# A change to a kernel

A Trainium2 kernel in raw Bass. Each change is traced through the code before it is run; then its result is given, and at the end why.

## The inputs

From the reference program:

~~~python
D_MODEL = 1024
BATCH = 1
SEQ = 1024
DEPTH = 1
D_MIX = D_MODEL
D_SGU = D_MIX // 2
SGU_GROUPS = 4
SGU_GROUP_DIM = D_SGU // SGU_GROUPS
CHUNK = 128
N_HEADS = 8
HEAD_DIM = (D_MIX - D_SGU) // N_HEADS
N_KV_HEADS = 2
GQA_GROUP = N_HEADS // N_KV_HEADS
ROT_DIM = HEAD_DIM // 4
ROPE_THETA = 500000.0
IDX_HEADS = 8
IDX_DIM = 64
TOPK_MAX = 256
Q_BLOCK = 128
D_FF = 4 * D_MODEL
EPS = 1e-6
COL_SIZES = (D_SGU, D_SGU,
             N_HEADS * HEAD_DIM,
             N_KV_HEADS * HEAD_DIM,
             N_KV_HEADS * HEAD_DIM,
             IDX_HEADS * IDX_DIM,
             IDX_DIM,
             IDX_HEADS)
D_IN = sum(COL_SIZES)
_first_inputs = first_inputs
_narrow_inputs = first_inputs
RWKV_WIDTH = D_MODEL // 2
RWKV_HEAD = 64
RWKV_HEADS = RWKV_WIDTH // RWKV_HEAD
DECAY_LORA = 64
AAA_LORA = 64
GATE_LORA = 128
LNX_EPS = 64e-5
DECAY_SCALE = math.exp(-0.5)
SSM_WIDTH = D_MODEL // 2
SSM_GROUP = 16
SSM_GROUPS = SSM_WIDTH // SSM_GROUP
SSM_STATE = 64
def setup_inputs(seed=0):
    out = dict(first_inputs(seed))
    for name, value in second_inputs(seed + 1).items():
        if name != "x":
            out[name + "_2"] = value
    return out
def setup_inputs(seed=0):
    import zlib
    import numpy as np
    out = dict(_drawn_inputs(seed))
    spreads = {}
    factors = {}
    for name, (base, spread) in spreads.items():
        noise = np.random.default_rng([zlib.crc32(name.encode()), seed]).standard_normal(out[name].shape)
        drawn = base * np.exp(spread * noise) if base else spread * noise
        out[name] = __import__('jax').numpy.asarray(drawn.astype(out[name].dtype))
    for name, factor in factors.items():
        out[name] = (out[name] * factor).astype(out[name].dtype)
    return out
~~~

## The kernel

This version passes the check below. Parts that the changes do not touch are left out, as marked.

~~~python
from contextlib import ExitStack
import numpy as np
import concourse.bass as bass
from concourse import mybir
P = 128
S = 1024
D = 1024
HALF = 512
KT = D // P
NT = S // P
D_SGU = 512
HEADS = 8
# ... lines 13 to 17 left out
WT = W2 // P
CH = 64
SHIFT_TILES = 14
GATE_TILES = 16
SSM_TILES = 16
RING = 4
# ... lines 24 to 37 left out
COLS = [
# ... lines 39 to 44 left out
COL_AT = {}
_n = 0
for _name, _k in COLS:
    COL_AT[_name] = (_n, _k)
# ... lines 49 to 59 left out
class Signal:
    def __init__(self, nc, ctx, name):
        self.sem = nc.alloc_semaphore(name) if ctx is None else ctx.enter_context(nc.semaphore(name))
# ... lines 63 to 66 left out
    def __init__(self, of, base, every=1):
        self.sem, self.of, self.base, self.every = of.sem, of, base, every
    def at(self, count):
        return self.of.n + self.base + self.every * count
class Core:
    def __init__(self, nc, ctx, dram):
        self.nc, self.ctx, self.dram = nc, ctx, dram
        self.names, self.shared, self.passing = {}, {}, None
        self.ring_order, self.ring_turn = [], 0
        self.psum = ctx.enter_context(nc.psum_tensor("psum", [P, 8, HALF], F32))
        self.ring = self.sbuf(ctx, "weight_ring", [P, RING, KT * P])
        self.cols = self.sbuf(ctx, "cols", [P, N_COLS])
# ... lines 79 to 81 left out
        self.setup = self.flag("setup_loaded")
        self.slab_loaded = [self.flag(f"slab_loaded_{i}") for i in range(RING)]
        self.slab_used = self.flag("slab_used")
        self.slab_high = self.flag("slab_high")
        self.slab_split = self.flag("slab_split")
        self.tile_high = self.flag("tile_high")
        self.tile_split = self.flag("tile_split")
        self.part_free = self.flag("part_free")
        self.acc_free = self.flag("acc_free")
        self.posted = self.flag("posted")
# ... lines 92 to 102 left out
        self.load_done = self.flag("load_done")
        self.store_done = self.flag("store_done")
    def sbuf(self, ctx, name, shape, dt=F32):
        n = self.names[name] = self.names.get(name, 0) + 1
        return ctx.enter_context(self.nc.sbuf_tensor(name if n == 1 else f"{name}_{n}", shape, dt))
    def turn_of_ring(self):
        turn, self.ring_turn = self.ring_turn, self.ring_turn + 1
        return 0 < turn < len(self.ring_order), (self.ring_order + [None])[min(turn + 1, len(self.ring_order))]
# ... lines 111 to 114 left out
    def pair(self, ctx, name, shape):
        return [self.sbuf(ctx, name + part, shape, F32R)[:] for part in ("_high", "_low")]
    def shared_flag(self, name):
        if name not in self.shared:
            self.shared[name] = Signal(self.nc, self.ctx, name)
        return self.shared[name]
    def flag(self, name):
        if self.passing is None:
            return Signal(self.nc, self.ctx, name)
        self.passing.append(Signal(self.nc, None, name))
        return self.passing[-1]
    def stay_busy(self, pe, bank, times):
        for _ in range(times):
            pe.matmul(self.psum[:, bank, 0:P], self.const("ident"), self.const("ident"), start=True, stop=True)
# ... lines 129 to 132 left out
    def col(self, name, t=0, n=1):
        at = COL_AT[name][0] + t
        return self.cols[:, at:at + n]
    def const(self, name):
        at, n = CONST_AT[name]
        return self.consts[:, at:at + n]
class Chain:
    def __init__(self, eng, of):
        self.eng, self.of, self.n = eng, of, of.n
    def step(self, ins):
        ins.then_inc(self.of.sem, 1)
        self.n += 1
        return self.n
    def wait(self, n=None):
        self.eng.wait_ge(self.of.sem, self.n if n is None else n)
    def __call__(self, ins):
        self.step(ins)
        self.wait()
def load_setup(nc, K):
    with nc.Block() as block:
        @block.sync
        def _(sp):
            sp.dma_start(K.cols[:], K.dram["cols"]).then_inc(K.setup.sem, 16)
            sp.dma_start(K.consts[:], K.dram["consts"]).then_inc(K.setup.sem, 16)
            sp.wait_ge(K.setup.sem, 32)
        @block.tensor
        def _(pe):
            pe.sem_inc(K.slab_used.sem, RING)
        @block.scalar
        def _(act):
            act.sem_inc(K.acc_free.sem, 2)
            act.sem_inc(K.posted.sem, 2)
    K.setup.n = 32
def split(dve, chain, x, high, low):
    sem, value = chain
    dve.tensor_copy(high, x).then_inc(sem, 1)
    dve.wait_ge(sem, value)
    return dve.tensor_tensor(out=low, in0=x, in1=high.bitcast(F32), op=ALU.subtract)
def round_tile(act, K, k, x, high):
    act.activation(high[:, k, :], x[:, k, :], ACT.Copy).then_inc(K.tile_high.sem, 1)
def rest_of_tile(dve, K, high0, k, x, high, low):
# ... lines 174 to 182 stand in the diff
    weights, cols = after
    for last in range(total - RING, total):
# ... lines 185 to 335 stand in the diff
    with ExitStack() as ctx:
        sq = K.sbuf(ctx, "squares", [P, 2, S])
        odd = K.sbuf(ctx, "odd_squares", [P, S])
        root = K.sbuf(ctx, "root", [P, S])
        pairs = tiles // 2
        odd0, pair0 = K.odd_ready.n, K.pair_summed.n
        sq0, used0, root0, scale0, scaled0 = (K.sq_ready.n, K.sq_used.n, K.root_ready.n,
                                              K.scale_ready.n, K.scaled.n)
        with nc.Block() as block:
            if side or store is not None:
                @block.sync
                def _(sp):
                    if side:
                        sp.dma_start(side[0], side[1]).then_inc(K.load_done.sem, 16)
                        K.load_done.n += 16
                        sp.wait_ge(K.load_done.sem, K.load_done.n)
                    if store is not None:
                        for t in range(tiles):
                            sp.wait_ge(K.scaled.sem, scaled0 + t + 1)
                            sp.dma_start(store[:, t, :], out[:, t, :]).then_inc(K.store_done.sem, 16)
                        K.store_done.n += 16 * tiles
                        sp.wait_ge(K.store_done.sem, K.store_done.n)
            @block.scalar
            def _(act):
                for p in range(pairs):
                    if p >= 2:
                        act.wait_ge(K.sq_used.sem, used0 + p - 1)
                    act.activation(sq[:, p % 2, :], src[:, 2 * p, :], ACT.Square).then_inc(K.sq_ready.sem, 1)
                act.wait_ge(K.sq_used.sem, used0 + pairs)
                act.activation(root[:], K.psum[:, 4:6, :], ACT.Ln, scale=1.0 / size, bias=K.col(eps)) \
# ... lines 366 to 368 left out
                if bias is not None:
                    for t in range(tiles):
                        act.wait_ge(K.scaled.sem, scaled0 + t + 1)
                        ins = act.activation(out[:, t, :], out[:, t, :], ACT.Identity, bias=bias(t))
                        ins.then_inc(K.act_done.sem, 1)
            @block.tensor
            def _(pe):
                for p in range(pairs):
                    pe.wait_ge(K.pair_summed.sem, pair0 + p + 1)
                    for h in range(2):
                        mm = pe.matmul(K.psum[:, 4 + h, :], K.const("ones"),
                                       sq[:, p % 2, h * HALF:(h + 1) * HALF],
                                       start=(p == 0), stop=(p == pairs - 1))
                    mm.then_inc(K.sq_used.sem, 1)
# ... lines 383 to 403 left out
                def _(pool):
                    for t in range(1, tiles, 2):
                        pool.wait_ge(K.scaled.sem, scaled0 + t + 1)
                        pool.tensor_tensor(out=out[:, t, :], in0=src[:, t, :], in1=add[:, t, :], op=ALU.add)
# ... lines 408 to 418 left out
        def _(sp):
            for to, of in pairs:
                sp.dma_start(to, of).then_inc(K.load_done.sem, 16)
                K.load_done.n += 16
            sp.wait_ge(K.load_done.sem, K.load_done.n)
# ... lines 424 to 440 left out
def opening(nc, K, x, of, cos, sin, room, w_val):
    LATER = 2 * KT
    psum = K.psum
    with ExitStack() as ctx:
# ... lines 445 to 448 left out
        landed = [K.shared_flag(f"landed_{n}") for n in range(4)]
        landed0 = [f.n for f in landed]
        row_kept, w_val_landed = K.shared_flag("mod_row_kept"), K.shared_flag("w_val_landed")
        used0, loaded0, load0 = K.slab_used.n, [f.n for f in K.slab_loaded], K.load_done.n
        sq0, sq_used0, root0, dve0, act0, pe0 = (f.n for f in (K.sq_ready, K.sq_used, K.root_ready, K.dve_done,
                                                               K.act_done, K.pe_done))
        _, after = K.turn_of_ring()
        at = {}
        with nc.Block() as block:
            @block.sync
            def _(sp):
                sp.dma_start(pos_i[:], K.dram["positions"].broadcast_to([P, S])).then_inc(K.load_done.sem, 16)
                for half in range(2):
                    tiles = slice(4 * half, 4 * half + 4)
                    sp.dma_start(x[:, tiles, :], of[:, tiles, :]).then_inc(landed[half].sem, 16)
                for s in range(LATER):
                    sp.wait_ge(K.slab_used.sem, used0 + s + 1)
                    sp.dma_start(K.ring[:, s % RING, :], K.dram["w_ada"][s]).then_inc(K.slab_loaded[s % RING].sem, 16)
                sp.dma_start(w_val, K.dram["w_val"]).then_inc(w_val_landed.sem, 16)
                prefetch(sp, K, after, used0, LATER)
            @block.tensor
            def _(pe):
# ... lines 471 to 477 left out
                pe.wait_ge(K.slab_used.sem, used0 + RING + KT)
                for k in range(KT):
                    s = KT + k
                    pe.wait_ge(K.slab_loaded[s % RING].sem, loaded0[s % RING] + 16 * (s // RING + 1))
# ... lines 482 to 498 left out
            def _(dve):
# ... lines 500 to 509 left out
                for k in range(KT):
# ... lines 511 to 514 left out
                    else:
                        dve.wait_ge(K.slab_used.sem, used0 + RING + k)
                        ins = dve.scalar_tensor_tensor(out=part, in0=w, scalar=silu_c[:, k:k + 1], in1=part,
# ... lines 518 to 535 left out
            def _(act):
# ... lines 537 to 550 left out
                act.activation(root, psum[:, 4:6, :].rearrange("p b f -> p (b f)"), ACT.Ln, scale=1.0 / D,
                               bias=K.col("eps")).then_inc(K.root_ready.sem, 1)
# ... lines 553 to 560 left out
        for f, many in ((landed[0], 16), (landed[1], 16), (K.load_done, 16), (K.slab_used, LATER), (K.sq_ready, KT),
                        (K.sq_used, KT), (K.pe_done, 2), (K.act_done, 3), (K.root_ready, 2), (row_kept, 1),
                        (w_val_landed, 16)):
# ... lines 564 to 566 left out
def rotated_product(nc, K, x, parts, rot, cos, sin, room, val, w_idx, w_val):
    N = 10
    weights = K.dram["w_rot"]
    high, low = parts
    psum = K.psum
    used0, loaded0 = K.slab_used.n + RING, [f.n for f in K.slab_loaded]
    ahead, after = K.turn_of_ring()
    assert ahead
    with ExitStack() as ctx:
        w_high = K.sbuf(ctx, "weight_high", [P, 2, KT * P], F32R)
        w_low = K.sbuf(ctx, "weight_low", [P, 2, KT * P], F32R)
        turned = room[:, 0:2 * S].rearrange("p (a s) -> p a s", a=2)
        slots = [room[:, 2 * S:3 * S], room[:, 3 * S:4 * S], rot[:, N - 2, :], rot[:, N - 1, :]]
        landed = [K.shared_flag(f"landed_{n}") for n in range(4)]
        landed0 = [f.n for f in landed]
        mod_added, values_made, values_copied = K.shared_flag("mod_added"), K.pe_done, K.dve_done
        LATER = 4 * KT
        high0, split0, tile0, xhigh0, kept0 = K.slab_high.n, K.slab_split.n, K.tile_split.n, K.tile_high.n, K.acc_free.n + 2
# ... lines 585 to 590 left out
        with nc.Block() as block:
            @block.sync
            def _(sp):
                def load(t):
                    sp.wait_ge(K.slab_split.sem, split0 + t - RING + 1)
                    sp.dma_start(K.ring[:, t % RING, :], weights[t]).then_inc(K.slab_loaded[t % RING].sem, 16)
# ... lines 597 to 646 left out
            def _(act):
                for k in range(KT):
                    round_tile(act, K, k, x, high)
                for t in range(N):
                    wait_used(act, t)
                    if t == N - 2:
                        act.wait_ge(mod_added.sem, mod_added.n + LATER)
                    act.activation(rot[:, t, :], two(2 * (t % 2)), ACT.Copy).then_inc(K.acc_free.sem, 1)
            @block.vector
            def _(dve):
# ... lines 657 to 678 left out
                def add_mod(q):
# ... lines 680 to 684 left out
                    else:
                        dve.wait_ge(mod_added.sem, mod_added.n + q)
                        ins = dve.scalar_tensor_tensor(out=to, in0=slots[q % 4], scalar=weight, in1=to, op0=ALU.mult,
# ... lines 688 to 708 left out
    for f, many in ((mod_added, LATER), (values_made, NT), (values_copied, NT)) + tuple((f, 16 * LATER // 4) for f in landed):
# ... lines 710 to 716 left out
SIGNED = 2
# ... lines 718 to 725 left out
        psum = K.psum
# ... lines 727 to 732 left out
            def _(pe):
                for i, (b, h) in enumerate(steps):
                    if i >= BANKS:
                        pe.wait_ge(relu_done, i - BANKS + 1)
                    rows, n = slice((h % 2) * HD, (h % 2 + 1) * HD), (b + 1) * P
                    for lo in range(0, n, HALF):
                        w = min(HALF, n - lo)
                        mm = pe.matmul(psum[:, 2 * (i % BANKS) + lo // HALF, 0:w],
                                       rot[rows, QI + h // 2, b * P:(b + 1) * P], rot[rows, KI, lo:lo + w],
                                       start=True, stop=True)
                    mm.then_inc(scores_ready, 1)
            @block.scalar
            def _(act):
                for i, (b, h) in enumerate(steps):
                    act.wait_ge(scores_ready, i + 1)
                    if i >= RELUS:
                        act.wait_ge(score_added, i - RELUS + 1)
                    n = (b + 1) * P
                    act.activation(relu[:, i % RELUS, 0:n], keys(2 * (i % BANKS), n), ACT.Relu, scale=HD ** -0.5) \
                        .then_inc(relu_done, 1)
# ... lines 753 to 783 left out
    high, low = parts
# ... lines 785 to 789 left out
    ahead, after = K.turn_of_ring()
# ... lines 791 to 794 left out
        w_high = K.sbuf(ctx, "weight_high", [P, 2, KT * P], F32R)
        w_low = K.sbuf(ctx, "weight_low", [P, 2, KT * P], F32R)
        above = K.sbuf(ctx, "above", [P, 2, S], mybir.dt.uint8)
        signs = K.sbuf(ctx, "signs", [P, SIGNED, S], mybir.dt.bfloat16)
        count = K.sbuf(ctx, "count", [P, TILES])
        below = K.sbuf(ctx, "below_zero", [P, TILES])
        most, side, grow = (K.sbuf(ctx, n, [P, SIGNED]) for n in ("most_less", "side", "to_next"))
        take, sign, test, top = (ints(n, [P, TILES]) for n in ("bit_taken", "sign_bits", "test_bits", "top_bit"))
        step = ints("step_bits", [P, 31, TILES])
        w = K.sbuf(ctx, "w_spatial", [P, 4, P])
        bias = K.sbuf(ctx, "b_spatial", [P, 4, P])
        ms = K.sbuf(ctx, "mean_squares", [P, NT, 4])
        marks = K.sbuf(ctx, "marks", [P, (SCORED[NARROW] + 1) * P])[:]
        mixed = rot[:, 7:9, :].rearrange("p o (b f) -> p (o b) f", b=2)
# ... lines 809 to 811 left out
        used0, loaded0, load0 = K.slab_used.n, [f.n for f in K.slab_loaded], K.load_done.n
# ... lines 813 to 818 left out
        slab_high, high0 = K.slab_high.sem, K.slab_high.n
        with nc.Block() as block:
            @block.sync
            def _(sp):
                sp.dma_start(w[:], K.dram["w_spatial"]).then_inc(K.load_done.sem, 16)
                sp.dma_start(bias[:], K.dram["b_spatial"].broadcast_to([P, 4, P])).then_inc(K.load_done.sem, 16)
                for s in range(RING, slabs):
                    sp.wait_ge(K.slab_used.sem, used0 + s + 1)
                    sp.dma_start(K.ring[:, s % RING, :], K.dram["w_u"][s - RING]) \
                        .then_inc(K.slab_loaded[s % RING].sem, 16)
                prefetch(sp, K, after, used0, slabs)
# ... lines 830 to 1123 left out
        count, need = K.sbuf(ctx, "count", [P, 1]), K.sbuf(ctx, "ties_needed", [P, 1])
        turned = K.sbuf(ctx, "p_turned_sbuf", [P, 2, NT, 2, 4, P])
        low = K.sbuf(ctx, "minus_max", [P, 2, HEADS])
        total = K.sbuf(ctx, "exp_sum", [P, SUMS, HEADS])
# ... lines 1128 to 1137 left out
        psum = K.psum
# ... lines 1139 to 1165 left out
            def _(pool):
                pool.memset(power[:], -0.5).then_inc(power_set, 1)
                pool.wait_ge(power_set, 1)
                for a in range(NT):
                    m = ms[:, a % 2:a % 2 + 1]
                    pool.wait_ge(mean_made, a + 1)
                    pool.tensor_tensor(out=m, in0=m, in1=power[:], op=ALU.pow).then_inc(inverted, 1)
# ... lines 1173 to 1354 left out
                def store(a):
                    b = order[a]
                    dve.wait_ge(y_turned, a + 1)
                    dve.tensor_tensor(out=out[:, :, b * P:(b + 1) * P],
                                      in0=psum[:, VALUES + a % 2, :].rearrange("p (j t) -> p j t", t=P),
                                      in1=K.col("g_out_attn", 0, 4).unsqueeze(2).broadcast_to([P, 4, P]),
                                      op=ALU.mult).then_inc(y_stored, 1)
# ... lines 1362 to 1395 left out
def mix_and_ffn(nc, K, x_twin, room_twin, hid_twin, weights, x_from, w_up, w_down, gain, bias, first, x_dram, kept, out=None):
# ... lines 1397 to 1399 left out
    ahead, after = K.turn_of_ring()
    assert ahead
    halves = (slice(0, HALF), slice(HALF, S))
    (x, x_operand), (room, room_operand), (hid_b, hid_operand) = x_twin, room_twin, hid_twin
    psum = K.psum
    ones = K.const("ones")
    used0, loaded0 = K.slab_used.n + RING, [f.n for f in K.slab_loaded]
# ... lines 1407 to 1417 left out
    for who, many in SQUARES:
        begin.append(len(takers))
        for _ in range(many):
# ... lines 1421 to 1436 left out
    for n, (what, _) in enumerate(steps):
# ... lines 1438 to 1443 left out
        parts, parts_operand = K.twin(ctx, "weight_parts", [P, 4 * KT * P])
        late, late_operand = K.twin(ctx, "late_terms", [P, 2 * KT * HALF])
        stage = K.sbuf(ctx, "stage", [P, 5 * HALF])
# ... lines 1447 to 1481 left out
        rounded0, split0, load0 = pair_rounded.n + MIX, pair_split.n + MIX, K.load_done.n
# ... lines 1483 to 2216 left out
                def step(ins):
                    made[0] += 1
                    ins.then_inc(tmp_made.sem, 1)
# ... lines 2220 to 2566 left out
    for f, many in ((w_rounded, SLABS + 2 * PAIRS + STEPS), (w_split, SLABS + 2 * PAIRS + STEPS),
                    (pair_rounded, OPERANDS + 5 + STEPS), (pair_split, OPERANDS + 5 + STEPS),
                    (product, len(order) + tiles_by[-1]), (kept_by_act, 3 * PAIRS + 3 * OUTS), (relus_done, 4 * PAIRS),
                    (hidden_made, 4 * PAIRS), (h_made, 2 * KT), (h_shifted, 2 * KT if first else 0), (t_made, 4), (x_stored, 32),
                    (w_added_up, 3 * PAIRS + w_adds_by[-1]), (seeded, PAIRS), (c_made, 2 * PAIRS + 4 * OUTS), (t_hid, 3 * PAIRS),
                    (early_added, 0 if first else 3 * OUTS),
# ... lines 2573 to 2600 left out
    dram = K.dram
    high, low = parts
    gate, bonus = h[:, 0:WT, :], h[:, WT:2 * WT, :]
    N = SHIFT_TILES + GATE_TILES
    psum = K.psum
    used0, loaded0 = K.slab_used.n + RING, [f.n for f in K.slab_loaded]
    high0, split0, tile0, xhigh0 = K.slab_high.n, K.slab_split.n, K.tile_split.n, K.tile_high.n
# ... lines 2608 to 2610 left out
    ahead, after = K.turn_of_ring()
# ... lines 2612 to 2632 left out
        w_high = K.sbuf(ctx, "weight_high", [P, 2, KT * P], F32R)
        w_low = K.sbuf(ctx, "weight_low", [P, 2, KT * P], F32R)
# ... lines 2635 to 2642 left out
        dt, are, small, em, theta, turns, cos, sin, half, t0, t1, nr, ar, ai, rden, cr, ci = (
            buf(n, (P, M)) for n in (
                "dt", "are", "dt_are", "expm1", "theta", "theta_turns", "cos_theta", "sin_theta", "sin_half", "s5_t0",
                "s5_t1", "nr", "abar_re", "abar_im", "rden", "coef_re", "coef_im"))
# ... lines 2647 to 2655 left out
        rest = flat[:, 2 * M * P + 2 * M * PW * 16:]
# ... lines 2657 to 2660 left out
        product = spare[:, 0:M * PW * 16].rearrange("p (s m c) -> p s m c", s=M, m=PW)
# ... lines 2662 to 2710 left out
                def mix(n):
                    t, to = SHIFT_ORDER[n], zm[:, room_of(n), 1:S]
                    dve.wait_ge(K.acc_free.sem, free0 + n + 1)
                    dve.scalar_tensor_tensor(out=to, in0=banks(n).rearrange("p b f -> p (b f)")[:, 0:S - 1],
                                             scalar=K.col("mu", t), in1=to, op0=ALU.mult, op1=ALU.add) \
                        .then_inc(K.posted.sem, 1)
# ... lines 2717 to 2729 left out
                    done(("before", j, g), dve.tensor_tensor(out=tmp[:, g, :], in0=run[:, g, :], in1=rate[:, g, :],
                                                             op=ALU.subtract))
# ... lines 2732 to 2944 left out
                def load(n):
                    sp.wait_ge(K.slab_split.sem, split0 + n - RING + 1)
                    sp.dma_start(K.ring[:, n % RING, :],
                                 dram["w_shift"][SHIFT_ORDER[n]] if n < SHIFT_TILES else dram["w_gates"][n - SHIFT_TILES]) \
                        .then_inc(K.slab_loaded[n % RING].sem, 16)
# ... lines 2950 to 3055 left out
                        pe.wait_ge(act_sem, act_at["gate", j - 2, g])
# ... lines 3057 to 3109 left out
                                pe.wait_ge(act_sem, act_at["gate", WT - 1, 1])
# ... lines 3111 to 3142 left out
                    act.wait_ge(pe_sem, pe_at["gate", j, g])
                    done(("gate", j, g), act.activation(gate[:, j, at(g)], psum[:, 4 + (2 * j + g) % 4, :], ACT.Copy))
                def drain(j, g):
                    act.wait_ge(pe_sem, pe_at["rates", j, g])
                    if j:
                        act.wait_ge(dve_sem, dve_at["b", j - 1, g])
                    done(("rate", j, g), act.activation(rate[:, g, :], psum[:, 4, :], ACT.Sigmoid, bias=K.col("w0", j)))
                    done(("a", j, g), act.activation(a[:, g, :], psum[:, 5, :], ACT.Sigmoid, bias=K.col("a0", j)))
# ... lines 3151 to 3157 left out
                    act.wait_ge(dve_sem, dve_at["before", j, g])
# ... lines 3159 to 3223 left out
    for f, many in ((K.slab_used, N), (K.slab_high, N), (K.slab_split, N), (K.tile_high, KT), (K.tile_split, KT),
                    (K.acc_free, N), (K.posted, SHIFT_TILES), (K.load_done, 32 + 16 * LOADS), (win_turned, 2), (lag_made, 2), (stage_copied, 16),
                    (skip_added, 2), (stage_stored, 64), (made_stored, 32), (K.pe_done, len(PE_EVENTS)),
                    (K.act_done, len(ACT_EVENTS)), (decay_stored, 32 * WT),
                    (early[0], EARLY * WT), (early[1], EARLY * WT), (late[0], LATE * WT), (late[1], LATE * WT),
                    (gates_stored[0], 8 * GATE_TILES), (gates_stored[1], 8 * GATE_TILES)):
# ... lines 3230 to 3232 left out
def rwkv_chunks(nc, K, parts_dram, con, decay, y, bonus, gate, room, more_room, u_tokens, u_dram):
    H, LEVELS = HEADS, 4
    with ExitStack() as ctx:
# ... lines 3236 to 3295 left out
        with nc.Block() as block:
# ... lines 3297 to 3635 left out
            def _(dve):
# ... lines 3637 to 3703 left out
                def norm(n):
# ... lines 3705 to 3709 left out
                    for j in range(WT):
                        ins = dve.scalar_tensor_tensor(out=at[:, j, :], in0=at[:, j, :], scalar=K.col("lnx_w", j),
# ... lines 3712 to 3760 left out
            def _(pool):
# ... lines 3762 to 3776 left out
                def decays(n):
                    if n:
                        pool.wait_ge(m_made, n)
                    for c in range(2):
                        ins = pool.tensor_tensor(
# ... lines 3782 to 3802 left out
BLOCK = 8
PW = BLOCK + 1
def u2_tokens(nc, K, parts, room, con, decay, decay_dram):
# ... lines 3806 to 3809 left out
    with ExitStack() as ctx:
# ... lines 3811 to 3818 left out
        high0, split0, ready0, copied0 = K.slab_high.n, K.slab_split.n, K.pe_done.n, K.act_done.n
# ... lines 3820 to 3859 left out
            def _(act):
                for m in range(BLOCK):
                    act.wait_ge(K.pe_done.sem, ready0 + m + 1)
                    act.activation(stage[:, :, m, :], K.psum[:, m, :].rearrange("p (n c) -> p n c", c=16), ACT.Copy) \
                        .then_inc(K.act_done.sem, 1)
# ... lines 3865 to 3873 left out
def rwkv_output(nc, K, out, y, parts, g_a, gate_dram, s5, s5_dram, u_dram):
# ... lines 3875 to 3877 left out
    weights = K.dram["w_rwkv_proj"]
    high, low = parts
    psum = K.psum
    used0, loaded0 = K.slab_used.n + RING, [f.n for f in K.slab_loaded]
    high0, split0, tile0, xhigh0 = K.slab_high.n, K.slab_split.n, K.tile_split.n, K.tile_high.n
    free0, gated0, load0, pool0 = K.acc_free.n + 2, K.posted.n + 2, K.load_done.n, K.pool_done.n
    ahead, after = K.turn_of_ring()
    assert ahead
    LOADS = 2 + 2 * B
    with ExitStack() as ctx:
        w_high = K.sbuf(ctx, "weight_high", [P, 2, WT * P], F32R)
        w_low = K.sbuf(ctx, "weight_low", [P, 2, WT * P], F32R)
        landed = [K.shared_flag(f"landed_{n}") for n in range(4)]
        landed0 = [f.n for f in landed]
# ... lines 3892 to 3895 left out
        with nc.Block() as block:
# ... lines 3897 to 3918 left out
            def _(pool):
                pool.wait_ge(K.tile_split.sem, tile0 + WT)
                pool.wait_ge(K.slab_split.sem, split0 + 2)
                pool.memset(toeplitz, 0.0).then_inc(K.pool_done.sem, 1)
            @block.tensor
            def _(pe):
                K.stay_busy(pe, 7, 4)
                for n in range(N):
# ... lines 3927 to 3929 left out
                    for k in range(WT):
                        if n == 0:
                            pe.wait_ge(K.tile_split.sem, tile0 + k + 1)
                        cols = slice(k * P, (k + 1) * P)
# ... lines 3934 to 3940 left out
            def _(act):
                for k in range(WT):
                    round_tile(act, K, k, y, high)
                for n in range(N):
                    wait_used(act, n)
                    act.activation(out[:, n, :], banks(n).rearrange("p b f -> p (b f)"), ACT.Copy) \
                        .then_inc(K.acc_free.sem, 1)
            @block.vector
            def _(dve):
# ... lines 3950 to 3959 left out
                for n in range(N):
# ... lines 3961 to 3964 left out
                    dve.tensor_tensor(out=out[:, n, :], in0=out[:, n, :], in1=g_a[:, n, :], op=ALU.mult) \
                        .then_inc(K.posted.sem, 1)
# ... lines 3967 to 3972 left out
def ssm_blocks(nc, K, s5, u, y):
# ... lines 3974 to 3976 left out
    with ExitStack() as ctx:
# ... lines 3978 to 3983 left out
        (u_turned, u_copied, v_ready, out_ready, out_copied, y_turned, y_made) = (K.flag(n).sem for n in (
# ... lines 3985 to 3990 left out
        with nc.Block() as block:
# ... lines 3992 to 4032 left out
            def _(pe):
# ... lines 4034 to 4064 left out
                def add_states(four):
                    if four == 0:
                        pe.wait_ge(q_landed.sem, q_landed.n + 16)
                    for o in range(2):
                        pe.wait_ge(K.dve_done.sem, at["states", four, o])
                        for g in range(2):
                            rows = slice(g * HD, (g + 1) * HD)
# ... lines 4072 to 4101 left out
                K.stay_busy(pe, 0, 6)
# ... lines 4103 to 4120 left out
                        by_token = y[:, four, :].rearrange("p (b m) -> p m b", m=B)
                        act.activation(by_token[:, 4 * half:4 * half + 4, :],
                                       psum[:, 6 + half, :].rearrange("p (m b) -> p m b", m=4), ACT.Gelu) \
                            .then_inc(y_made, 1)
                for n in range(2 * QUADS):
                    copy_u(n)
                for four in range(QUADS):
                    copy_out(four)
                    make_y(four)
# ... lines 4130 to 4157 stand in the diff
        full, narrow = KT * P, WT * P
# ... lines 4159 to 4165 stand in the diff
        K.passing = []
        x_t = dram["x"].rearrange("(t p) s -> p t s", p=P)
        merged, merged_operand = K.twin(ctx, "merged", [P, KT, S])
        with ExitStack() as proj:
            rot = K.sbuf(proj, "q_k_qi_ki", [P, 10, S])
            val = K.sbuf(proj, "values", [P, NT, P])
            w_idx = K.sbuf(proj, "w_idx", [P, NT, HEADS])
            score = K.sbuf(proj, "score", [P, score_at(NT)])
            bits = K.sbuf(proj, "bit_table", [P, 2, 31], I32)
# ... lines 4175 to 4177 left out
            with ExitStack() as inner:
                parts = K.pair(inner, "h", [P, KT, S])
                with ExitStack() as angles:
# ... lines 4181 to 4194 left out
        with ExitStack() as mid:
            x2 = K.twin(mid, "x2", [P, KT, S])
            o, o_operand = K.twin(mid, "o", [P, FT // 2, HALF])
            mix_and_ffn(nc, K, x2, (merged, merged_operand), (o, o_operand), dram["w_out"], x_t, dram["w_ff1"], dram["w_ff2"], lambda t: K.mod[:, 32 + t:33 + t],
                      lambda t: K.mod[:, 24 + t:25 + t], True, x3, kept[0], lambda t: K.col("norm1_g", t))
# ... lines 4200 to 4202 left out
        gate_dram = nc.dram_tensor("ssm_gate_dram", (GATE_TILES, P, S), F32).ap()
# ... lines 4204 to 4206 left out
        gate, bonus = merged[:, 0:WT, :], merged[:, WT:2 * WT, :]
        with ExitStack() as split_h:
            parts = K.pair(split_h, "h", [P, KT, S])
            shift_and_features(nc, K, o[:].rearrange("p (t a) f -> p t (a f)", a=2), merged, parts, parts_dram, decay_dram, gate_dram, mag, s5_dram)
# ... lines 4211 to 4214 left out
        with ExitStack() as sm:
            y = K.sbuf(sm, "y", [P, WT, S])
            with ExitStack() as rw:
                M = SSM_TILES
# ... lines 4219 to 4231 left out
            yb = K.sbuf(sm, "yb", [P, KT, S])
# ... lines 4233 to 4269 left out
def lay_out(x):
# ... lines 4271 to 4290 left out
    cols = np.concatenate([columns(vec[name]) for name, _ in COLS], axis=1)
# ... lines 4292 to 4342 left out
def kernel(**inputs):
# ... lines 4344 to 4347 left out
    dram = {k[3:]: nc.dram_tensor(k, a.shape, mybir.dt.from_np(a.dtype), kind="ExternalInput").ap()
            for k, a in arrays.items()}
    name, shape = _OUT
    dram["out"] = nc.dram_tensor(name, shape, F32, kind="ExternalOutput").ap()
# ... lines 4352 to 4354 left out
~~~

## The check

Each version is built for the chip and then run in the instruction-level simulator with its race detector on. The run must end, and the outputs must be finite and agree with the reference within bounds. A version can fail by a data race, a semaphore race, a deadlock, NaN or inf, wrong values, a read of memory that it has not written, or a refusal by the build. The simulator fills memory that was never written with NaN and refuses most reads of bytes that still belong to an earlier tile.

## Change 1, to the kernel above

~~~diff
--- before.py
+++ after.py
@@ -174,9 +174,6 @@
     dve.wait_ge(K.tile_high.sem, high0 + k + 1)
     dve.tensor_tensor(out=low[:, k, :], in0=x[:, k, :], in1=high[:, k, :].bitcast(F32), op=ALU.subtract) \
         .then_inc(K.tile_split.sem, 1)
-def first_slabs(sp, K, weights, cols):
-    for slot in range(RING):
-        sp.dma_start(K.ring[:, slot, 0:cols], weights[slot]).then_inc(K.slab_loaded[slot].sem, 16)
 def prefetch(sp, K, after, used0, total):
     if after is None:
         return
@@ -185,151 +182,6 @@
         slot = last % RING
         sp.wait_ge(K.slab_used.sem, used0 + RING + last + 1)
         sp.dma_start(K.ring[:, slot, 0:cols], weights[slot]).then_inc(K.slab_loaded[slot].sem, 16)
-def dense(nc, K, weights, n_tiles, kg, kt, rhs, width, step, on="scalar", post=None, parts=None, to_split=None,
-          side=None, before=None, store=None, stored=None, start=None):
-    un = 4 if kg == 1 else 2
-    loops, rest = n_tiles // un, n_tiles % un
-    per = un * kg
-    spans = [(lo, min(HALF, width - lo)) for lo in range(0, width, HALF)]
-    used0, accfree0, post0 = K.slab_used.n, K.acc_free.n, K.posted.n
-    high0, split0, tile0 = K.slab_high.n, K.slab_split.n, K.tile_split.n
-    loaded0 = [s.n for s in K.slab_loaded]
-    uses = per // RING
-    total = n_tiles * kg
-    psum = K.psum
-    ahead, after = K.turn_of_ring()
-    def acc(j):
-        b = 2 * (j % 2)
-        return psum[:, b:b + len(spans), 0:spans[0][1]]
-    def over_tiles(eng, tile, peel=0):
-        if loops - peel > 0:
-            with eng.Fori(0, loops - peel) as i:
-                for j in range(un):
-                    tile(i, j)
-        for t in range(max(0, loops - peel) * un, n_tiles):
-            tile(t // un, t % un)
-    with ExitStack() as ctx:
-        if parts:
-            w_high = K.sbuf(ctx, "weight_high", [P, 2, kt * P], F32R)
-            w_low = K.sbuf(ctx, "weight_low", [P, 2, kt * P], F32R)
-        block = ctx.enter_context(nc.Block())
-        @block.sync
-        def _(sp):
-            def load(i, j):
-                for s in range(j * kg, (j + 1) * kg):
-                    if isinstance(i, int) and i * per + s + RING >= total:
-                        continue
-                    sp.wait_ge(K.slab_used.sem, i * per + (used0 + RING + s + 1))
-                    sp.dma_start(K.ring[:, s % RING, 0:kt * P], weights[i * per + (s + RING)]) \
-                        .then_inc(K.slab_loaded[s % RING].sem, 16)
-                if store:
-                    sp.wait_ge(K.acc_free.sem, i * un + (accfree0 + 2 + j + 1))
-                    store(sp, i * un + j, j % 2)
-            if not ahead:
-                first_slabs(sp, K, weights, kt * P)
-            for to, of in side or []:
-                sp.dma_start(to, of).then_inc(K.load_done.sem, 16)
-            if store:
-                for sem in stored[0]:
-                    sp.sem_inc(sem, 16)
-            over_tiles(sp, load, peel=1)
-            prefetch(sp, K, after, used0, total)
-            if store:
-                for sem in stored[0]:
-                    sp.wait_ge(sem, stored[1])
-            if side:
-                sp.wait_ge(K.load_done.sem, K.load_done.n + 16 * len(side))
-        @block.tensor
-        def _(pe):
-            def tile(i, j):
-                pe.wait_ge(K.acc_free.sem, i * un + (accfree0 + j + 1))
-                for g in range(kg):
-                    s = j * kg + g
-                    slot = s % RING
-                    if parts:
-                        pe.wait_ge(K.slab_split.sem, i * per + (split0 + s + 1))
-                    else:
-                        pe.wait_ge(K.slab_loaded[slot].sem,
-                                   i * (16 * uses) + (loaded0[slot] + 16 * (s // RING + 1)))
-                    for k in range(kt):
-                        if to_split is not None and s == 0:
-                            pe.wait_ge(K.tile_split.sem, tile0 + k + 1)
-                        at = slice(k * P, (k + 1) * P)
-                        passes = [(K.ring[:, slot, at], rhs)]
-                        if parts:
-                            high, low = tiles_of(parts[0]), tiles_of(parts[1])
-                            passes = [(w_high[:, s % 2, at], high), (w_high[:, s % 2, at], low),
-                                      (w_low[:, s % 2, at], high)]
-                        for m, (w, x) in enumerate(passes):
-                            for h, (lo, n) in enumerate(spans):
-                                mm = pe.matmul(psum[:, 2 * (j % 2) + h, 0:n], w, x(g * kt + k, lo, n),
-                                               start=(g == 0 and k == 0 and m == 0),
-                                               stop=(g == kg - 1 and k == kt - 1 and m == len(passes) - 1))
-                    mm.then_inc(K.slab_used.sem, 1)
-            if to_split is not None:
-                K.stay_busy(pe, 7, 6)
-            over_tiles(pe, tile)
-            if post:
-                K.stay_busy(pe, 7, 22)
-        def drain(eng):
-            def tile(i, j):
-                if post:
-                    eng.wait_ge(K.posted.sem, i * un + (post0 + j + 1))
-                eng.wait_ge(K.slab_used.sem, i * per + (used0 + RING + (j + 1) * kg))
-                eng.wait_ge(K.setup.sem, 32)
-                if before:
-                    before(eng, i, j)
-                step(eng, acc(j), i * un + j, j % 2).then_inc(K.acc_free.sem, 1)
-            over_tiles(eng, tile)
-        if on == "scalar":
-            @block.scalar
-            def _(act):
-                if to_split is not None:
-                    for k in range(kt):
-                        round_tile(act, K, k, to_split, parts[0])
-                drain(act)
-        if on == "vector":
-            @block.vector
-            def _(dve):
-                drain(dve)
-        if post or parts:
-            @block.vector
-            def _(dve):
-                def split_slab(i, s):
-                    slot = s % RING
-                    dve.wait_ge(K.slab_used.sem, i * per + (used0 + RING + s - 1))
-                    dve.wait_ge(K.slab_loaded[slot].sem, i * (16 * uses) + (loaded0[slot] + 16 * (s // RING + 1)))
-                    split(dve, (K.slab_high.sem, i * per + (high0 + s + 1)), K.ring[:, slot, 0:kt * P],
-                          w_high[:, s % 2, :], w_low[:, s % 2, :]).then_inc(K.slab_split.sem, 1)
-                def finish(i, j):
-                    if parts:
-                        for s in range(j * kg + 1, (j + 1) * kg + 1):
-                            if not isinstance(i, int) or i * per + s < total:
-                                split_slab(i, s)
-                    if post:
-                        dve.wait_ge(K.acc_free.sem, i * un + (accfree0 + 2 + j + 1))
-                        dve.wait_ge(K.setup.sem, 32)
-                        post(dve, i * un + j, j % 2).then_inc(K.posted.sem, 1)
-                if parts:
-                    split_slab(0, 0)
-                if to_split is not None:
-                    for k in range(kt):
-                        rest_of_tile(dve, K, K.tile_high.n, k, to_split, parts[0], parts[1])
-                if start:
-                    start(dve)
-                over_tiles(dve, finish, peel=1 if parts else 0)
-    K.load_done.n += 16 * len(side or [])
-    K.slab_used.n += total
-    K.acc_free.n += n_tiles
-    K.posted.n += n_tiles if post else 0
-    K.slab_high.n += total if parts else 0
-    K.slab_split.n += total if parts else 0
-    K.tile_high.n += kt if to_split is not None else 0
-    K.tile_split.n += kt if to_split is not None else 0
-    for slot in range(RING):
-        K.slab_loaded[slot].n += 16 * sum(1 for s in range(total) if s % RING == slot)
-def tiles_of(x):
-    return lambda k, lo, n: x[:, k, lo:lo + n]
 def rms_norm(nc, K, ctx, src, tiles, out, gain, bias=None, add=None, size=None, eps="eps",
              side=None, store=None):
     size = size or tiles * P
@@ -4130,28 +3982,142 @@
     table_landed.n += 16
     q_landed.n += 16
 def combine(nc, K, ya, yb, ys, gate, gate_dram):
-    dram = K.dram
+    N, ACCS, width = 2 * KT, 3, WT * P
+    LAST = N - 1
+    used0, accfree0, post0 = K.slab_used.n, K.acc_free.n + 2, K.posted.n + 2
+    high0, split0, xhigh0, tile0 = K.slab_high.n, K.slab_split.n, K.tile_high.n, K.tile_split.n
+    loaded0 = [f.n for f in K.slab_loaded]
+    landed = [K.shared_flag(f"landed_{n}") for n in range(4)]
+    landed0 = [f.n for f in landed]
+    psum = K.psum
+    weights = [K.dram["w_glu"][n // 2 + KT * (n % 2)] for n in range(N)]
+    ahead, after = K.turn_of_ring()
+    assert ahead
+    def bias(t, half):
+        return K.col("b_glu", t + half * KT)
+    def halves(x):
+        return x.rearrange("p (b f) -> p b f", b=2)
     with ExitStack() as ctx:
-        stage = K.sbuf(ctx, "sigmoid", [P, 2, 2, HALF])
-        gated, mixed = K.flag("glu_gated"), K.flag("glu_mixed")
-        def bias(t, half):
-            return K.cols[:, bass.ds(t + COL_AT["b_glu"][0] + half * KT, 1)]
-        parts = K.pair(ctx, "ys", [P, WT, S])
-        def mix(dve, t, j):
-            tile = yb[:, bass.ds(t, 1), :].rearrange("p o (b f) -> p (o b) f", b=2)
-            g = gate[:, bass.ds(t, 1), :].rearrange("p o (b f) -> p (o b) f", b=2)
-            to = ya[:, bass.ds(t, 1), :].rearrange("p o (b f) -> p (o b) f", b=2)
-            dve.tensor_tensor(out=tile, in0=tile, in1=g, op=ALU.mult).then_inc(gated.sem, 1)
-            dve.wait_ge(gated.sem, t + 1)
-            dve.tensor_tensor(out=tile, in0=tile, in1=stage[:, j], op=ALU.mult).then_inc(mixed.sem, 1)
-            dve.wait_ge(mixed.sem, t + 1)
-            return dve.tensor_tensor(out=to, in0=to, in1=tile, op=ALU.add)
-        dense(nc, K, dram["w_glu"][0:KT], KT, 1, WT, None, S,
-              lambda eng, acc, t, j: eng.activation(yb[:, bass.ds(t, 1), :], acc, ACT.Identity, bias=bias(t, 0)),
-              parts=parts, to_split=ys, side=[(gate[:], gate_dram)])
-        dense(nc, K, dram["w_glu"][KT:2 * KT], KT, 1, WT, None, S,
-              lambda eng, acc, t, j: eng.activation(stage[:, j], acc, ACT.Sigmoid, bias=bias(t, 1)), post=mix,
-              parts=parts)
+        stage = K.sbuf(ctx, "sigmoid", [P, 2, S])
+        w_high = K.sbuf(ctx, "weight_high", [P, 2, width], F32R)
+        w_low = K.sbuf(ctx, "weight_low", [P, 2, width], F32R)
+        high, low = K.pair(ctx, "ys", [P, WT, S])
+        gated, mixed, half_ready, half_passed = (K.flag(n).sem for n in (
+            "glu_gated", "glu_mixed", "last_half_ready", "last_half_passed"))
+        def acc(n):
+            return psum[:, 2 * (n % ACCS):2 * (n % ACCS) + 2, :]
+        with nc.Block() as block:
+            @block.sync
+            def _(sp):
+                for q in range(4):
+                    sp.dma_start(gate[:, 2 * q:2 * q + 2, :], gate_dram[:, 2 * q:2 * q + 2, :]).then_inc(landed[q].sem, 16)
+                for n in range(RING, N):
+                    sp.wait_ge(K.slab_split.sem, split0 + n - RING + 1)
+                    sp.dma_start(K.ring[:, n % RING, 0:width], weights[n]).then_inc(K.slab_loaded[n % RING].sem, 16)
+                prefetch(sp, K, after, used0, N)
+            @block.tensor
+            def _(pe):
+                def product(n, h, k, left, x, first, last):
+                    return pe.matmul(acc(n)[:, h, :], left[:, n % 2, k * P:(k + 1) * P], x[:, k, h * HALF:(h + 1) * HALF],
+                                     start=first, stop=last)
+                def slab(n):
+                    if n >= ACCS:
+                        pe.wait_ge(K.acc_free.sem, accfree0 + n - ACCS + 1)
+                    pe.wait_ge(K.slab_split.sem, split0 + n + 1)
+                    for k in range(WT):
+                        for m, (left, x) in enumerate(((w_high, high), (w_high, low), (w_low, high))):
+                            for h in range(2):
+                                mm = product(n, h, k, left, x, k == 0 and m == 0, k == WT - 1 and m == 2)
+                    mm.then_inc(K.slab_used.sem, 1)
+                def first_slab():
+                    for k in range(WT):
+                        pe.wait_ge(K.tile_high.sem, xhigh0 + k + 1)
+                        if k == 0:
+                            pe.wait_ge(K.slab_high.sem, high0 + 1)
+                        for h in range(2):
+                            product(0, h, k, w_high, high, k == 0, False)
+                        if k == 0:
+                            pe.wait_ge(K.slab_split.sem, split0 + 1)
+                        for h in range(2):
+                            product(0, h, k, w_low, high, False, False)
+                        pe.wait_ge(K.tile_split.sem, tile0 + k + 1)
+                        for h in range(2):
+                            mm = product(0, h, k, w_high, low, False, k == WT - 1)
+                    mm.then_inc(K.slab_used.sem, 1)
+                def last_slab():
+                    pe.wait_ge(K.acc_free.sem, accfree0 + LAST - ACCS + 1)
+                    pe.wait_ge(K.slab_split.sem, split0 + N)
+                    for h in range(2):
+                        for k in range(WT):
+                            for m, (left, x) in enumerate(((w_high, high), (w_high, low), (w_low, high))):
+                                mm = product(LAST, h, k, left, x, k == 0 and m == 0, k == WT - 1 and m == 2)
+                        mm.then_inc(half_ready, 1)
+                    pe.sem_inc(K.slab_used.sem, 1)
+                K.stay_busy(pe, 7, 4)
+                first_slab()
+                for n in range(1, LAST):
+                    slab(n)
+                last_slab()
+                K.stay_busy(pe, 7, 10)
+            @block.scalar
+            def _(act):
+                for k in range(WT):
+                    round_tile(act, K, k, ys, high)
+                for n in range(LAST):
+                    t = n // 2
+                    act.wait_ge(K.slab_used.sem, used0 + RING + n + 1)
+                    if n % 2 == 0:
+                        act.activation(halves(yb[:, t, :]), acc(n), ACT.Identity, bias=bias(t, 0)).then_inc(K.acc_free.sem, 1)
+                    else:
+                        if t >= 2:
+                            act.wait_ge(K.posted.sem, post0 + t - 1)
+                        act.activation(halves(stage[:, t % 2, :]), acc(n), ACT.Sigmoid, bias=bias(t, 1)) \
+                            .then_inc(K.acc_free.sem, 1)
+                act.wait_ge(K.posted.sem, post0 + KT - 2)
+                for h in range(2):
+                    act.wait_ge(half_ready, h + 1)
+                    act.activation(stage[:, 1, h * HALF:(h + 1) * HALF], acc(LAST)[:, h, :], ACT.Sigmoid, bias=bias(KT - 1, 1)) \
+                        .then_inc(half_passed, 1)
+                act.sem_inc(K.acc_free.sem, 1)
+            @block.vector
+            def _(dve):
+                def split_slab(n):
+                    dve.wait_ge(K.slab_loaded[n % RING].sem, loaded0[n % RING] + 16 * (n // RING + 1))
+                    if n >= 2:
+                        dve.wait_ge(K.slab_used.sem, used0 + RING + n - 1)
+                    split(dve, (K.slab_high.sem, high0 + n + 1), K.ring[:, n % RING, 0:width], w_high[:, n % 2, :],
+                          w_low[:, n % 2, :]).then_inc(K.slab_split.sem, 1)
+                def gate_value(t):
+                    dve.wait_ge(landed[t // 2].sem, landed0[t // 2] + 16)
+                    dve.wait_ge(K.acc_free.sem, accfree0 + 2 * t + 1)
+                    dve.tensor_tensor(out=yb[:, t, :], in0=yb[:, t, :], in1=gate[:, t, :], op=ALU.mult).then_inc(gated, 1)
+                def mix(t, cols, count):
+                    dve.wait_ge(gated, t + 1)
+                    dve.tensor_tensor(out=yb[:, t, cols], in0=yb[:, t, cols], in1=stage[:, t % 2, cols], op=ALU.mult) \
+                        .then_inc(mixed, 1)
+                    dve.wait_ge(mixed, count)
+                    return dve.tensor_tensor(out=ya[:, t, cols], in0=ya[:, t, cols], in1=yb[:, t, cols], op=ALU.add)
+                split_slab(0)
+                for k in range(WT):
+                    rest_of_tile(dve, K, xhigh0, k, ys, high, low)
+                split_slab(1)
+                for n in range(LAST):
+                    if n + 2 < N:
+                        split_slab(n + 2)
+                    if n % 2 == 0:
+                        gate_value(n // 2)
+                    else:
+                        dve.wait_ge(K.acc_free.sem, accfree0 + n + 1)
+                        mix(n // 2, slice(0, S), n // 2 + 1).then_inc(K.posted.sem, 1)
+                for h in range(2):
+                    dve.wait_ge(half_passed, h + 1)
+                    ins = mix(KT - 1, slice(h * HALF, (h + 1) * HALF), KT + h)
+                ins.then_inc(K.posted.sem, 1)
+    for f, many in ((K.slab_used, N), (K.acc_free, N), (K.posted, KT), (K.slab_high, N), (K.slab_split, N),
+                    (K.tile_high, WT), (K.tile_split, WT)) + tuple((f, 16) for f in landed):
+        f.n += many
+    for slot in range(RING):
+        K.slab_loaded[slot].n += 16 * (N // RING)
 def build(nc, dram):
     with ExitStack() as ctx:
         K = Core(nc, ctx, dram)
@@ -4159,7 +4125,7 @@
         K.ring_order = [
             (dram["w_ada"], full), (dram["w_rot"], full), (dram["w_v"], full),
             (dram["w_out"], full), ([dram["w_shift"][t] for t in SHIFT_ORDER], full), (dram["w_u2"], full),
-            (dram["w_rwkv_proj"], narrow), (dram["w_glu"][0:KT], narrow), (dram["w_glu"][KT:2 * KT], narrow),
+            (dram["w_rwkv_proj"], narrow), ([dram["w_glu"][n // 2 + KT * (n % 2)] for n in range(2 * KT)], narrow),
             (dram["w_out2"], full),
         ]
         load_setup(nc, K)
~~~

### Trace

1. The diff, in order.
 - `first_slabs`, `dense` and `tiles_of` are removed.
 - `combine` is rewritten as one block over N = 16 slabs. It uses three accumulators (banks 0-1, 2-3, 4-5), bank 7 for `stay_busy`, a `stage` of [P,2,S], `w_high`/`w_low` of [P,2,width] and the pair `ys`. Its semaphores are `landed[0..3]`, `slab_loaded`, `slab_used`, `acc_free`, `posted`, `slab_high`, `slab_split`, `tile_high` and `tile_split`, plus the flags `gated`, `mixed`, `half_ready` and `half_passed`.
 - `ring_order` merges its two `w_glu` entries into one interleaved list.

2. Do removed names still have callers? The only printed callers of `dense` were the two in the old `combine`. `rotated_product`, `mix_and_ffn`, `rwkv_output` and `shift_and_features` call `turn_of_ring` themselves. Some lines are left out, and no printed line calls a removed name.

3. Ring turns. The list now has nine entries. `rwkv_output` takes turn 6 and prefetches entry 7, and `combine` takes turn 7 (`ahead` true) and prefetches `w_out2`. The second `mix_and_ffn` takes turn 8, where 0 < 8 < 9 holds and `after` is None. One call replaces two, so the numbering stays aligned.

4. Slab contents. Entry 7 gives slots 0..3 = w_glu[0], [8], [1], [9], and `weights[n]` in `combine` uses the same formula. Even n uses `bias(t, 0)` with tile t; odd n uses `bias(t, 1)` with tile t+8. n=15 gives tile 15 and `bias(KT - 1, 1)`. Values and biases match the old pairing.

5. Bases. Setup gave `slab_used` RING extra and `acc_free` and `posted` 2 extra each. The code uses `used0 + RING`, `acc_free.n + 2` and `posted.n + 2`. `slab_loaded` advances 64 per slot: one prefetched load and three new ones per slot. Totals at the end:
 - `slab_used` 15 from matmuls + 1 from `sem_inc` = 16.
 - `acc_free` 15 + 1 = 16.
 - `posted` 7 + 1 = 8.
 - `slab_high` and `slab_split` 16, `tile_high` and `tile_split` 4 if WT = 4 (either way WT each).
 All match the tuple that advances `f.n`.

6. Is a ring slot overwritten before its reader is done? The load of n=4 waits for `split0 + 1`, set by the subtraction of slab 0; its copy was waited on inside `split`. PE reads only `w_high`/`w_low`. n=15 waits for `split0 + 12`, slab 11. Prefetch of last=15 waits for `used0+RING+16`, whose last increment is `pe.sem_inc`, placed after PE's wait for `split0 + N`. By then DVE has read slot 3, even if the matmuls have not finished.

7. Weight halves. `split_slab(n)` for n >= 2 waits for `used0 + RING + n - 1`, i.e. slab n-2. For n=2 that is +1, slab 0; for n=15 it is +14, slab 13. Slots n%2 are free each time.

8. First slab. k=0 waits `tile_high` +1 and `slab_high` +1 before w_high x high, `slab_split` +1 before w_low, and `tile_split` +1 before low. DVE produces `slab_high`, `slab_split` and `tile_split` in the order split_slab(0), rest_of_tile. `rest_of_tile` receives `xhigh0`, the tile base and not the slab base. `start` is true only on the first matmul per bank and `stop` on the last, so the three-term sum is whole.

9. PSUM. Slab 3 reuses banks 0-1 and waits for `accfree0 + 1` (slab 0 drained). Slab 15 also lands in banks 0-1 and waits for `accfree0 + 13`, the drain of slab 12. In the last slab PE writes bank 1 while ACT reads bank 0. The Trainium skill's PSUM page says different banks run clean, and `half_ready` is attached to the final matmul of each bank. Bank 7 has no reader here.

10. Stage reuse. ACT for t >= 2 waits `post0 + t - 1`: t=2 needs mix 0, t=6 needs mix 4. The last waits `post0 + 6`, mix 5, the earlier user of slot 1. `posted` rides on the add, which follows a wait on `mixed`, so the stage read is complete.

11. DVE mix. `gate_value(t)` waits for its landed quarter and `accfree0 + 2t + 1`, so yb tile t is written. Odd n waits `accfree0 + n + 1`, then `gated` t+1 and `mixed` t+1. After t=6 `mixed` is 7. The halves use counts 8 and 9 = KT+0, KT+1, and `half_passed` 1 and 2. `gated` reaches 8 at n=14. Same-engine hazards all carry a wait.

12. Deadlock? At n DVE first needs slab n used, which needs split n (made at n-2) and drain n-3. The ACT drain of odd n needs mix at n-4. For n=5: ACT needs mix 0 (DVE n=1), which needs split_slab(3), slab 1 used. Every dependency points backward. At the end ACT needs mix 5, from n=11. No cycle closes.

13. Is `pe.sem_inc` a hazard? The Trainium skill's PSUM page says a sequencer-only increment waits for dispatch, not completion. ACT's wait `used0 + RING + 15` is meant for slab 14. If the increment overtook slab 14's last matmul, it could meet that wait early. Between them PE has two waits, neither on slab 14, and 24 matmuls if WT = 4, plus their weight loads, which could fit the queue. So the order rests on how this increment is emitted and treated: an engine-ordered increment closes it. The printed code does not show that lowering.

14. `act.sem_inc(K.acc_free.sem, 1)` has the same form. DVE's wait `accfree0 + 15` belongs to drain 14. Before the increment ACT waits for both halves of slab 15. PE completes slab 15 after slab 14, but neither wait names completion of drain 14. The margin is larger; the question is the same.

15. Gate loads. The four pieces cover tiles 0..7 and each waits at `landed0 + 16`. All `landed` counts advance by 16. The argument expression for `gate_dram` is left out. The old copy of `gate[:]` from it fits a three-dimensional view.

16. Space and operands. `stage` stays 8 KiB; `w_high`/`w_low` and `ys` keep their sizes. Only ACT and DVE read PSUM or SBUF operands, each of legal form. `K.col` replaces the same column slice.

17. Weighing. Counts, slots, banks and waits all close. The riskiest access is ACT's read of slab 14 from banks 4-5, for which `mm.then_inc(K.slab_used.sem, 1)` is the intended guard. The standalone `sem_inc` after it leaves a possible semaphore race. PE's program order closes it if standalone increments are kept behind earlier ones. The forecast is a pass, with the semaphore race as the main alternative.

Verdict before the run: it passes the check (chance of passing: 74 in 100).

### Result

The version failed with a semaphore race.

~~~text
SemaphoreRace: PE (I-22019) increments semaphore 105:slab_used from 111 to 112 and is not ordered after SP (I-21588)'s wait for it >= 111, which can be met by PE (I-21992) (incremented it to 111) and also by this update: on hardware the wait may pass after either.
~~~

## Trying a fix

Step 13 found it: I-22019, the standalone `pe.sem_inc` taking `slab_used` from 111 to 112, is not ordered behind I-21992, slab 14's last matmul, which SP's prefetch wait for 111 counts. A completing matmul must carry the count. Step 14's `act.sem_inc` has the same slip.

~~~diff
--- before.py
+++ after.py
@@ -4052,6 +4052,5 @@
                             for m, (left, x) in enumerate(((w_high, high), (w_high, low), (w_low, high))):
                                 mm = product(LAST, h, k, left, x, k == 0 and m == 0, k == WT - 1 and m == 2)
-                        mm.then_inc(half_ready, 1)
-                    pe.sem_inc(K.slab_used.sem, 1)
+                        mm.then_inc(K.slab_used.sem if h else half_ready, 1)
                 K.stay_busy(pe, 7, 4)
                 first_slab()
@@ -4076,8 +4075,10 @@
                 act.wait_ge(K.posted.sem, post0 + KT - 2)
                 for h in range(2):
-                    act.wait_ge(half_ready, h + 1)
+                    if h == 0:
+                        act.wait_ge(half_ready, 1)
+                    else:
+                        act.wait_ge(K.slab_used.sem, used0 + RING + N)
                     act.activation(stage[:, 1, h * HALF:(h + 1) * HALF], acc(LAST)[:, h, :], ACT.Sigmoid, bias=bias(KT - 1, 1)) \
-                        .then_inc(half_passed, 1)
-                act.sem_inc(K.acc_free.sem, 1)
+                        .then_inc(K.acc_free.sem if h else half_passed, 1)
             @block.vector
             def _(dve):
@@ -4111,5 +4112,8 @@
                         mix(n // 2, slice(0, S), n // 2 + 1).then_inc(K.posted.sem, 1)
                 for h in range(2):
-                    dve.wait_ge(half_passed, h + 1)
+                    if h == 0:
+                        dve.wait_ge(half_passed, 1)
+                    else:
+                        dve.wait_ge(K.acc_free.sem, accfree0 + N)
                     ins = mix(KT - 1, slice(h * HALF, (h + 1) * HALF), KT + h)
                 ins.then_inc(K.posted.sem, 1)
~~~

The sixteenth `slab_used` and `acc_free` increments now ride on the second half's last matmul and activation, so each completes behind the fifteenth on its own engine. Totals stay 16 each, and each half still has one signal for its reader. Both handoffs remain per half and point forward, so no cycle arises. The remaining risk is a second fault elsewhere in the rewritten block or in the left-out lines that follow it; a pass is likely. Chance of passing: 88 in 100.

The patched version passed the check.

The pass confirms that moving both final increments onto the second half's last matmul and activation removes the reported race, though nothing was run on a chip. It cures the fault and gives up nothing: both per-half handoffs remain. No message named the `acc_free` slip and no run tested its hunks alone, so that part rests on the code. The try says that a completing matmul must carry the count, which is too strict: a wait on PE for slab 14's own count before the bare increment would also have ordered it. The printed lines show no other place to mend.

## Why change 1 failed

The deciding rule is on the PSUM page of the Trainium skill: a sequencer instruction waits only until earlier engine instructions are dispatched, so its increment is no completion signal. Before the change, `dense` put every `slab_used` increment on a matmul with `mm.then_inc(K.slab_used.sem, 1)`, and the TensorE page says that matmuls complete in program order.

A chip could be harmed (not run). The reported SP wait is benign: PE's wait for `split0 + N` means ring slot 2 is already read. But ACT's wait `used0 + RING + n + 1` at n = 14 asks for the same count, and an early pass reads banks 4-5 while slab 14 is still written, a bank collision. TensorE's queue is 64 deep, so 24 matmuls may be queued by then.

The trace in hindsight. Step 13 reached the defect and then set it aside: "the order rests on how this increment is emitted". Step 17 added that program order closes it if standalone increments are kept behind earlier ones. The page cited in step 13 already says the opposite for sequencer increments, and the step had shown that neither PE wait covers slab 14. That was enough to forecast a semaphore race.

Of the prefetch waits, step 6 examined only that of `last` = 15 and passed over `last` = 14. That is the one the message names, since it waits for the fifteenth count of the block. Step 5 compared totals only; a total of 16 does not show which instruction supplies the fifteenth increment.

Step 14 left `act.sem_inc(K.acc_free.sem, 1)` as "the same question" with a larger margin. DVE's wait for `accfree0 + 15` at n = 14 is exposed in the same way: `half_ready` comes from PE and does not show that drain 14 completed. So step 11's "so yb tile t is written" does not hold for t = 7, and step 17's "waits all close" is false. In the patched version the last activation carries that increment.

Step 16 says that only ACT and DVE read PSUM or SBUF operands. That is false for SBUF, since PE's matmuls read `w_high`, `w_low` and the `ys` pair there, but it has no part in this failure.

To carry over. Where a change adds a bare `sem_inc` to a counter that engine instructions also increment, list every wait whose count is meant to be reached without it. The increment is safe for such a wait if it is ordered after that wait, or after the increments that the wait counts. Look for a wait or an explicit drain on the issuing engine that proves one or the other, because dispatch order proves neither.
